# A change to a kernel

A Trainium2 kernel in raw Bass. Each change is traced through the code before it is run; then its result is given, and at the end why.

## The inputs

From the reference program:

~~~python
D_MODEL = 1024
BATCH = 1
SEQ = 512
DEPTH = 2
DEC_BATCH = 8
DEC_SEQ = 1
PAST_LEN = 4096
PAGE_SIZE = 128
N_MIXERS = 2
N_ML = (DEPTH + 1) // 2
N_GD = DEPTH // 2
N_MEM = 256
D_FF = 2816
FFN_RES = 0.5
EPS = 1e-6
ML_HEADS = 4
ML_DV = D_MODEL // ML_HEADS
ML_DQK = ML_DV // 2
ML_CHUNK = 64
ML_PROJ = 2 * ML_HEADS * ML_DQK + 2 * D_MODEL + 2 * ML_HEADS
GD_HEADS = 8
GD_DK = 128
GD_DV = D_MODEL // GD_HEADS
GD_CONV = 4
GD_CHUNK = 64
GD_QKV = 2 * GD_HEADS * GD_DK + GD_HEADS * GD_DV
GD_PROJ = GD_QKV + GD_HEADS * GD_DV + 2 * GD_HEADS
XA_HEADS = 4
XA_DH = D_MODEL // XA_HEADS
kernel_name = 'hybrid_mlstm_gdn_macaron_memory_step'
~~~

The reference program's inputs, by name, type and shape:

~~~text
x_prompt: float32 [1, 512, 1024]
x_sample: float32 [8, 1, 1024]
mem_prompt: float32 [1, 256, 1024]
cache_mem_k: float32 [2, 8, 256, 4, 256]
cache_mem_v: float32 [2, 8, 256, 4, 256]
state_mlstm_C: float32 [1, 8, 4, 128, 256]
state_mlstm_n: float32 [1, 8, 4, 128]
state_mlstm_m: float32 [1, 8, 4]
state_gdn_S: float32 [1, 8, 8, 128, 128]
state_gdn_conv: float32 [1, 8, 3, 3072]
g_ffn1: float32 [2, 1024]
ffn1_w_gate: float32 [2, 1024, 2816]
ffn1_w_up: float32 [2, 1024, 2816]
ffn1_w_down: float32 [2, 2816, 1024]
g_mix: float32 [2, 1024]
ml_w_in: float32 [1, 1024, 3080]
ml_b_i: float32 [1, 4]
ml_b_f: float32 [1, 4]
ml_g_head: float32 [1, 1024]
ml_w_out: float32 [1, 1024, 1024]
gd_w_in: float32 [1, 1024, 4112]
gd_conv_w: float32 [1, 4, 3072]
gd_a_log: float32 [1, 8]
gd_dt_bias: float32 [1, 8]
gd_g_out: float32 [1, 128]
gd_w_out: float32 [1, 1024, 1024]
g_xattn: float32 [2, 1024]
g_mem: float32 [2, 1024]
xa_w_q: float32 [2, 1024, 1024]
xa_w_k: float32 [2, 1024, 1024]
xa_w_v: float32 [2, 1024, 1024]
xa_w_o: float32 [2, 1024, 1024]
g_ffn2: float32 [2, 1024]
ffn2_w_gate: float32 [2, 1024, 2816]
ffn2_w_up: float32 [2, 1024, 2816]
ffn2_w_down: float32 [2, 2816, 1024]
g_final: float32 [1024]
~~~

## The kernel

This version passes the check below. Parts that the changes do not touch are left out, as marked.

~~~python
from contextlib import ExitStack, contextmanager
import concourse.bass as bass
from concourse import mybir
ALU = mybir.AluOpType
ACT = mybir.ActivationFunctionType
AX = mybir.AxisListType
F32 = mybir.dt.float32
F32R = mybir.dt.float32r
BF16 = mybir.dt.bfloat16
P = 128
D = 1024
KC = D // P
LP = 512
# ... lines 14 to 25 left out
MLH = 4
# ... lines 27 to 31 left out
class Own:
    def __init__(self, eng, sem):
        self.eng, self.sem, self.base, self.k, self.i, self.per = eng, sem, 0, 0, None, 0
    def link(self, ins):
        self.k += 1
        ins.then_inc(self.sem, 1)
        n = self.base + self.k
        self.eng.wait_ge(self.sem, n if self.i is None else self.i * self.per + n)
# ... lines 40 to 49 left out
        self.sem, self.n, self.at = sem, len(names), {x: k + 1 for k, x in enumerate(names)}
        assert len(self.at) == self.n
        self.told = 0
    def done(self, ins, *name, r=0):
        assert self.told % self.n + 1 == self.at[name], (name, self.told)
        self.told += 1
        ins.then_inc(self.sem, 1)
    def wait(self, eng, *name, r=0):
        eng.wait_ge(self.sem, r * self.n + self.at[name])
def halves(ap):
    return ap.rearrange("p (a b) -> p a b", a=2)
def program(nc, a, o):
    with ExitStack() as ctx:
# ... lines 63 to 79 left out
        sq = sb("sq", [P, 2, T])
# ... lines 81 to 90 left out
        mhalf = sb("mhalf", [P, 128])
# ... lines 92 to 113 left out
        NP = FC
# ... lines 115 to 137 left out
        M = ctx.enter_context(nc.psum_tensor("M", [P, 4, 512], F32))
# ... lines 139 to 168 left out
        dve_own = sem("dve_own")
# ... lines 170 to 186 left out
            p.per_tile = 2 if kind == "down" else 1
# ... lines 188 to 205 left out
        def ffn(which, l, gain_after):
# ... lines 207 to 213 left out
            def down(i, j):
# ... lines 215 to 230 left out
        ML_QK, ML_V, ML_O = [phase(name, "proj", 8, KC, by4(cols_src(a["ml_w_in"][0][:, at * P:(at + 8) * P])),
# ... lines 232 to 234 left out
        ML_OUT = out_proj("ml_out", a["ml_w_out"][0], "g_xattn:0", 0)
# ... lines 236 to 267 left out
        pm = put("pm", [P, 24, T])
# ... lines 269 to 276 left out
        ml_t8 = put("ml_t8", [P, 12, 64])
# ... lines 278 to 285 left out
        ml_y_hi = nc.alloc_sbuf_tensor_at("ml_y_hi", [P, KC, T], F32R, offset=base)
        ml_y_lo = nc.alloc_sbuf_tensor_at("ml_y_lo", [P, KC, T], F32R, offset=base + 8 * T * 4)
# ... lines 288 to 364 left out
        def rhs_of(ph):
            if ph.kind == "down":
                return None, None
            if ph.name == "ml_out":
                return ml_y_hi, ml_y_lo
# ... lines 370 to 373 left out
            if ph.kind == "memkv":
                return memg_hi, memg_lo
            return xg_hi, xg_lo
        def pe_unit(pe, ph, j, i, extra=None, apart=True):
# ... lines 378 to 383 left out
            first, last = (j % 2 == 0, j % 2 == 1) if ph.per_tile == 2 else (True, True)
            pe.wait_ge(w_split, i * 4 + (u + 1))
            if first and not (tau < 2 and isinstance(i, int) and i == 0):
                pe.wait_ge(acc_free, i * (4 // ph.per_tile) + (tau - 1))
            sides = range(1 if ph.kind == "memkv" else 2)
# ... lines 389 to 392 left out
            for n, (k, these) in enumerate(order):
                wh = w_hi[:, slot, k * P:(k + 1) * P]
                wl = w_lo[:, slot, k * P:(k + 1) * P]
                begin, end = first and k == 0, last and k == ph.kn - 1
                if extra and n * ph.kn % len(order) == 0:
                    extra(n * ph.kn // len(order))
                for h in these:
                    if ph.kind == "memkv":
                        out, m = ACC[:, 2 * pair, 0:NMEM], slice(0, NMEM)
                    else:
                        out, m = ACC[:, 2 * pair + h, 0:TH], slice(h * TH, h * TH + TH)
                    xh = hid_hi[k0 + k][:, m] if ph.kind == "down" else hi[:, k0 + k, m]
                    xl = hid_lo[:, k0 + k, m] if ph.kind == "down" else lo[:, k0 + k, m]
# ... lines 406 to 414 left out
        def pe_norm_bc(pe, r):
            pe.wait_ge(nrm_pow, r + 1)
            for g in range(NTG):
# ... lines 418 to 424 stand in the diff
                    if j == 1 and k == 3 and r is not None:
                        pe_norm_bc(pe, r)
                    if j == 0 and r is not None:
# ... lines 428 to 433 stand in the diff
                        second()
                    if k == 5 and j in mid:
                        mid[j]()
                if j in before:
# ... lines 438 to 444 stand in the diff
                assert ph.units == 8
                for j in range(4):
# ... lines 447 to 452 stand in the diff
                            mid[4 + j]()
                    pe_unit(pe, ph, j, 1, extra)
            elif ph.units > 4:
                with pe.Fori(1, ph.units // 4) as i:
                    for j in range(4):
                        pe_unit(pe, ph, j, i)
        def sp_phase(sp, ph, first=True, others=True, after={}):
            def unit(i, j):
                u = ph.u0 + j
                if not (isinstance(i, int) and u + 4 * i < 4):
                    sp.wait_ge(w_split, i * 4 + (u - 3))
                if ph.kind == "down" and isinstance(i, int) and i == 0:
                    Q.sp_room(sp, ph.ff, j)
                sp.dma_start(raw[:, j, 0:ph.kn * P].rearrange("p (k c) -> p k c", c=P), ph.src(i, j)).then_inc(w_in[j], 16)
                if isinstance(i, int) and 4 * i + j in after:
# ... lines 468 to 486 left out
        def dve_split(dve, ph, i, j, d):
# ... lines 488 to 492 left out
        def split_next(split, eng, ph, j):
            q = ph.next
            u = q.u0 + j - 2
            n = q.kn * P
            s = j % 2
            if split is act_split:
                eng.wait_ge(w_in[j - 2], 16 * (u // 4 + 1))
                eng.wait_ge(mm_done, u - 1)
                eng.activation(w_hi[:, s, 0:n], raw[:, j - 2, 0:n], ACT.Copy).then_inc(w_hi_done, 1)
            else:
                eng.wait_ge(w_hi_done, u + 1)
                eng.tensor_tensor(w_lo[:, s, 0:n], raw[:, j - 2, 0:n], w_hi[:, s, 0:n].bitcast(F32),
                                  ALU.subtract).then_inc(w_split, 1)
        def act_chunk(act, c, res, gain, ready):
# ... lines 507 to 511 left out
            else:
# ... lines 513 to 516 left out
                act.activation(sq[:, c % 2, :], x[:, c, :], ACT.Square).then_inc(sq_done, 1)
# ... lines 518 to 521 left out
        def pool_chunks(pool, res):
            for c in range(1, KC):
# ... lines 524 to 526 left out
                pool.tensor_tensor(ssq[:], ssq[:], sq[:, c % 2, :], ALU.add).then_inc(ssq_added, 1)
            pool_power(pool, res)
        def pool_power(pool, res):
            pool.wait_ge(nrm_ms, res + 1)
            pool.tensor_tensor(rtok[:], msq[:], mhalf[0:TG, 0:NTG], ALU.pow).then_inc(nrm_pow, 1)
# ... lines 532 to 543 left out
        def act_phase(act, ph, after={}, first_write=None, first={}):
# ... lines 545 to 572 left out
        def conv_silu(act, q):
# ... lines 574 to 576 left out
            act.activation(gp[:, CONV[q], 0:LP], sq[:, q % 2, 0:LP], ACT.Silu).then_inc(cv_silu, 1)
            if q < 16:
                if q == 0:
                    act.wait_ge(nrm_tok, GD_K.norm + 1)
                if q >= 2:
                    gd_pe.wait(act, "sq", q - 2)
                act.wait_ge(cv_silu, q + 1)
                gd_act.done(act.activation(sqb(q), gp[:, CONV[q], 0:LP], ACT.Square), "sq", q)
        def dve_phase(dve, own, ph, after={}, first={}):
# ... lines 586 to 588 left out
            def step(i, j, last):
                if first and 4 * i + j in first:
                    first[4 * i + j]()
                unit_step(i, j, last)
                if after and 4 * i + j in after:
                    after[4 * i + j]()
            def conv_step(i, j, last):
# ... lines 596 to 604 left out
                split_ahead(dve_split, dve, ph, i, j, last)
# ... lines 606 to 608 left out
                own.link(dve.tensor_scalar(sq[:, s, 0:LP], tmp[:, s, 0:LP], w(0), None, ALU.mult))
                for tap in (1, 2, 3):
                    ins = dve.scalar_tensor_tensor(sq[:, s, 0:LP], tmp[:, s, tap:tap + LP], w(tap), sq[:, s, 0:LP],
                                                   ALU.mult, ALU.add)
                    if tap < 3:
                        own.link(ins)
                    else:
                        ins.then_inc(cv_acc, 1)
            def unit_step(i, j, last):
# ... lines 618 to 624 stand in the diff
                pair = t % 2
                dve.wait_ge(mm_done, i * 4 + (ph.u0 + j + 1))
                tau1 = ph.t0 + t + 1
                if ph.res is not None:
                    c = 2 * i + t if ph.per_tile == 2 else 4 * i + t
                    y = acc_of(pair)
                    if ph.kind == "down":
# ... lines 632 to 637 left out
                elif ph.kind == "q":
# ... lines 639 to 648 left out
                elif ph.kind in ("proj", "projz"):
                    to = {"proj": pm, "projz": gp}[ph.kind]
                    n = i * 4 + (ph.n0 + j)
                    dst = to[:, bass.ds(n, 1), :].rearrange("p o (a b) -> p (o a) b", a=2)
                    dve.tensor_tensor(dst, acc_of(pair), halves(R[:]), ALU.mult).then_inc(acc_free, 1)
                elif ph.kind == "memkv":
# ... lines 655 to 660 stand in the diff
                step_no_split(step, dve, ph, 0, 0)
                for j in range(1, 4):
                    step(0, j, its == 1)
                start = 1
# ... lines 665 to 682 left out
        def split_ahead(split, eng, ph, i, j, last):
            if skip_split[0]:
                return
            if not last or j < 2:
                split(eng, ph, i, j, 2)
            elif ph.next is not None:
                split_next(split, eng, ph, j)
# ... lines 690 to 697 left out
        def steps(name, names):
            return Steps(sem(name), [n if isinstance(n, tuple) else (n,) for n in names])
# ... lines 700 to 783 left out
        def dve_setup(dve, own):
# ... lines 785 to 794 left out
            def squares(c):
                dve.wait_ge(sq_done, c + 1)
                if c > 1:
                    dve.wait_ge(ssq_added, c - 1)
                dve.tensor_tensor(ssq[:], ssq[:], sq[:, c % 2, :], ALU.add).then_inc(ssq_added, 1)
# ... lines 800 to 813 left out
        def act_setup(act):
# ... lines 815 to 820 left out
            def squares(c):
                if c > 2:
                    act.wait_ge(ssq_added, c - 2)
                act.activation(ssq[:] if c == 0 else sq[:, c % 2, :], x[:, c, :], ACT.Square).then_inc(sq_done, 1)
# ... lines 825 to 865 left out
        class Quads:
# ... lines 867 to 971 left out
            def pe_pair(self, pe, f, u, i=None):
# ... lines 973 to 975 left out
                last = u == NP - 1
# ... lines 977 to 1010 left out
            def high(self, act, ph, u, group):
                f = ph.ff
                if group == "57":
                    act.wait_ge(q_sum, self.summed(f, u, "57"))
                elif group == "63":
                    act.wait_ge(q_sum, self.summed(f, u, "3"))
                else:
                    self.raw_wait(act, f, u)
                if group == "4" and u >= 4:
                    act.wait_ge(q_mm, self.made(f, u - 2, "4"))
                elif group == "2":
                    act.wait_ge(q_mm, self.made(f, u - 1, "4"))
                elif group != "4" and u >= 3:
                    act.wait_ge(q_mm, max(self.made(f, u - 1, name) for name in group))
                elif group == "12":
                    act.wait_ge(w_split, ph.u0 + 4)
                    act.wait_ge(mm_done, ph.u0 + 1)
                elif group != "4" or u == 3:
                    act.wait_ge(mm_done, ph.u0 + 4)
                act.activation(self.part(u, group, 0), self.source(u, group), ACT.Copy).then_inc(q_high, 1)
            def low(self, dve, ph, u, group):
                dve.wait_ge(q_high, self.split(ph.ff, u, group))
                dve.tensor_tensor(self.part(u, group, 1), self.source(u, group), self.part(u, group, 0).bitcast(F32),
                                  ALU.subtract).then_inc(q_split, 1)
# ... lines 1035 to 1217 left out
            def silu(self, act, f, u, t):
# ... lines 1219 to 1222 left out
                act.activation(sq[:, t], sq[:, t], ACT.Silu).then_inc(silu_done, 1)
# ... lines 1224 to 1388 left out
        def act_mem(act, own, l, ready):
            def squares():
                ready()
                act.wait_ge(at_in, 16 * (l + 1))
                for m in range(MT):
                    ins = act.activation(memT[:].rearrange("p c m -> p (c m)")[:, m * D:(m + 1) * D], memN[:, m, :],
                                         ACT.Square, accum_out=macc[:, m:m + 1])
                at_act.done(ins, "msq")
# ... lines 1397 to 1401 left out
            def high():
                at_dve.wait(act, "memT", r=l)
                for c in range(KC):
                    ins = act.activation(memg_hi[:, c, :], memT[:, c, :], ACT.Copy, scale=gcol(f"g_mem:{l}", c))
                at_act.done(ins, "memhi")
            return {1: squares, 2: scaled, 4: high}
        def dve_mem(dve, own, l):
            def mean():
                at_act.wait(dve, "msq", r=l)
                at_dve.done(dve.tensor_scalar(macc, macc, 1.0 / D, EPS, ALU.mult, ALU.add), "ms")
# ... lines 1412 to 1414 left out
            def low():
                at_act.wait(dve, "memhi", r=l)
                for c in range(KC):
                    ins = dve.scalar_tensor_tensor(memg_lo[:, c, :], memT[:, c, :], gcol(f"g_mem:{l}", c),
                                                   memg_hi[:, c, :].bitcast(F32), ALU.mult, ALU.subtract)
                at_dve.done(ins, "memlo")
            return {1: mean, 4: to_sbuf, 5: low}
        def pool_mem(pool, l):
            at_dve.wait(pool, "ms", r=l)
# ... lines 1424 to 1504 left out
        def pe_attn(pe, l, phs):
# ... lines 1506 to 1535 left out
            for h in range(XH):
# ... lines 1537 to 1546 left out
                if h > 0:
                    at_dve.wait(pe, "yl", h - 1, r=l)
# ... lines 1549 to 1573 left out
        def act_attn(act, own, l):
# ... lines 1575 to 1580 left out
            def high(h):
                at_pe.wait(act, "o", h, r=l)
                at_act.done(act.activation(ay_hi[:, 2 * h:2 * h + 2, 0:LP], M[:, 2:4, :], ACT.Copy), "yh", h)
# ... lines 1584 to 1598 left out
            at_pe.wait(act, "y8", r=l)
# ... lines 1600 to 1638 left out
        def dve_attn(dve, own, l):
            def lo(h):
                at_act.wait(dve, "yh", h, r=l)
                at_dve.done(dve.tensor_tensor(ay_lo[:, 2 * h:2 * h + 2, 0:LP], M[:, 2:4, :],
                                              ay_hi[:, 2 * h:2 * h + 2, 0:LP].bitcast(F32), ALU.subtract), "yl", h)
# ... lines 1644 to 1647 left out
            def normed(h):
                at_act.wait(dve, "e", h, r=l)
                own.link(dve.reciprocal(rd4, den4))
                at_dve.done(dve.tensor_tensor(pr[:], pr[:], rd4.unsqueeze(2).to_broadcast([P, TB, NMEM]), ALU.mult), "pn", h)
            bound(0)
            dve_v_low(dve, l, 0)
            normed(0)
            dve_v_low(dve, l, 1)
            bound(1)
            def low(h):
                at_act.wait(dve, "pT", h, r=l)
                at_dve.done(dve.tensor_tensor(prT_lo[:], ACC[:, 0:2, :], prT_hi[:].bitcast(F32), ALU.subtract), "pl", h)
            for h in range(XH - 1):
                low(h)
                normed(h + 1)
# ... lines 1663 to 1665 left out
            low(XH - 1)
            at_pe.wait(dve, "pv", NS - 1, r=l)
            at_dve.done(dve.tensor_copy(o8n.rearrange("p (a b) -> p a b", a=2), ACC[0:NS, 2:4, :]), "o8")
            at_act.wait(dve, "y8", r=l)
# ... lines 1670 to 1673 left out
        ml_pe = steps("ml_pe", ["gates", "n0", "small"]
                      + [("vT", 0), ("kT", 0), ("kT", 1), ("vT", 1), ("vT", 2), ("kT", 2), ("kT", 3), ("vT", 3), ("hs", 1, 0),
                         ("vT", 4), ("hs", 1, 1), "n8", ("vT", 5), ("st", 0), "k8", ("vT", 6), ("st", 1), "mrow"]
                      + [("vT", 7), ("S", 0), ("hs", 2, 0), ("num", 0), ("st", 2), ("hs", 2, 1), ("nsq", 0), ("S", 1),
                         ("hs", 0, 0), ("num", 1), ("rb", 0), ("hs", 0, 1), ("nsq", 1), ("S", 2),
                         ("hs", 3, 0), ("num", 2), ("rb", 1), ("hs", 3, 1), ("nsq", 2), ("S", 3), ("num", 3), ("rb", 2), "nsq8"]
                      + [("nsq", 3), "v8", ("rb", 3)]
                      + [("out", h, q) for h in ML_UPD for q in range(2)])
# ... lines 1682 to 1696 stand in the diff
        ml_cin = [sem(f"ml_cin{h}") for h in range(MLH)]
        ml_cout = [sem(f"ml_cout{h}") for h in range(MLH)]
        ml_rows = sem("ml_rows")
        ml_pc = sem("ml_pc")
        ml_out = sem("ml_out")
        class MLstm:
# ... lines 1703 to 1709 left out
            rt = keep[:, 236:252]
# ... lines 1711 to 1717 left out
            g4 = slice(0, MLH)
# ... lines 1719 to 1728 left out
            def sq(self):
# ... lines 1730 to 1753 left out
            def pe_hooks(self, pe):
# ... lines 1755 to 1826 left out
                def outputs(h):
                    if h == 0:
                        ml_act.wait(pe, "vN", 7)
                    else:
                        ml_dve.wait(pe, "ms", h - 1)
# ... lines 1832 to 1850 left out
                def sample_sums():
                    ml_dve.wait(pe, "sq8")
                    ml_pe.done(pe.matmul(M[:, 3, 64:128], ones[:], ml_t8[:, 8, :], start=True, stop=True), "nsq8")
                q = {0: lambda: (value_rows(7), scores(0)), 1: lambda: (outputs(0), state(2, 4, 2))}
                for h in range(1, MLH):
                    q[2 * h] = lambda h=h: (self.squares(pe, h - 1), scores(h))
                    q[2 * h + 1] = lambda h=h: (outputs(h), self.spread(pe, h - 1), sample_sums() if h == MLH - 1 else None)
                low = {2 * n + 2: lambda h=h: self.state_query(pe, h, 1) for n, h in enumerate((2, 0, 3))}
                return {2: lambda: ml_pe.done(pe_gates(pe, 0), "gates"), 7: small_rows}, v, q, low
            def state_query(self, pe, h, e):
                pe.wait_ge(ml_cin[h], 16 * (1 + h // 3))
                at = 16 * [2, 0, 1, 3][h] + e * NS
                for b in range(NS):
                    mm = pe.matmul(M[:, 3, at + b:at + b + 1], self.C_one(h, b)[:, e * P:(e + 1) * P],
                                   pm[:, h, LP + b:LP + b + 1], start=True, stop=True)
                ml_pe.done(mm, "hs", h, e)
            def squares(self, pe, h):
                halved = h < MLH - 1
                if halved:
                    ml_pool.wait(pe, "sa", h)
                else:
                    ml_act.wait(pe, "sq", h)
                for b in range(TB):
                    for e in range(1 if halved else 2):
                        mm = pe.matmul(M[:, 3, 4 + b:5 + b], self.sq()[:, e * TB + b], ones[:, 0:1],
                                       start=e == 0, stop=halved or e == 1)
                ml_pe.done(mm, "nsq", h)
            def spread(self, pe, h):
                ml_pool.wait(pe, "rt", h)
                for b in range(TB):
                    r = self.by_head(self.rt, h)[:, b:b + 1]
# ... lines 1882 to 1895 stand in the diff
                    h, q = ML_UPD[n // 2], n % 2
                    if q == 0:
                        ml_act.wait(pe, "Ud", n // 2)
                    if n >= 2:
                        ml_dve.wait(pe, "C", ML_UPD[n // 2 - 1], q)
                    elif n == 0:
                        ml_act.wait(pe, "v8")
                    for k in range(2):
                        b = 4 * q + 2 * k
                        mm = pe.matmul(M[:, 2 * q + k, :], self.k8[:, h * P:(h + 1) * P],
# ... lines 1906 to 1914 stand in the diff
                    ml_dve.wait(act, "graw")
                    own.link(act.activation(rw[2][g], rw[0][g], ACT.Identity, bias=small[g, 0:1]))
                    own.link(act.activation(rw[3][g], rw[1][g], ACT.Abs, bias=small[g, 1:2]))
# ... lines 1918 to 1931 left out
                def weights_keys():
# ... lines 1933 to 1936 left out
                    ml_act.done(act.activation(pm[:, 4:8, :], pm[:, 4:8, :], ACT.Copy, scale=float(P) ** -0.5), "ksc")
# ... lines 1938 to 1963 left out
                def squares(h):
                    ml_pe.wait(act, "num", h)
                    if h > 0:
                        ml_pe.wait(act, "nsq", h - 1)
                    ml_act.done(act.activation(self.sq(), M[:, 0:2, :].rearrange("p e (b t) -> p (e b) t", b=TB), ACT.Square), "sq", h)
# ... lines 1969 to 1984 left out
                first = {2 * h + 1: lambda h=h: squares(h) for h in range(MLH)}
                q = {0: lambda: values(7), 1: lambda: (states(1), load_first(), weights(1)),
                     2: lambda: (store_states(), self.gate(act, 0)), 3: lambda: (load_last(), weights(2)),
                     4: lambda: (self.gate(act, 1), self.high(act, 0)), 5: lambda: weights(3),
                     6: lambda: (self.gate(act, 2), self.high(act, 1))}
                return qk, v, q, first
            def gate(self, act, h):
                act.wait_ge(acc_free, ML_O.t0 + 2 * h + 2)
                z = pm[:, 16 + 2 * h:18 + 2 * h, :]
                ml_act.done(act.activation(z, z, ACT.Sigmoid), "sig", h)
            def high(self, act, h):
                if h < MLH - 2:
                    ml_pool.wait(act, "y", h)
                else:
                    ml_dve.wait(act, "y", h)
                ml_pe.wait(act, "S", MLH - 1 if h > 0 else 1)
# ... lines 2001 to 2014 stand in the diff
                h = ML_UPD[n]
                if n == 0:
                    ml_act.wait(act, "v8")
# ... lines 2018 to 2026 left out
            def dve_hooks(self, dve, own):
                g = self.g4
                v2 = lambda ap: ap.rearrange("p (a b) -> p a b", a=2)
                t8 = lambda n: ml_t8[:, n, 0:32].rearrange("p (h b) -> p h b", h=MLH)
# ... lines 2031 to 2075 left out
                def sample_norm():
                    ml_act.wait(dve, "ksc")
                    own.link(dve.tensor_tensor(t8(0), self.n0T, wi, ALU.mult))
                    own.link(dve.tensor_tensor(t8(1), pm[:, 4:8, LP:T], wk, ALU.mult))
                    own.link(dve.tensor_tensor(t8(2), t8(0), t8(1), ALU.add))
                    own.link(dve.tensor_tensor(t8(9), pm[:, 0:4, LP:T], pm[:, 4:8, LP:T], ALU.mult))
                    own.link(dve.tensor_tensor(t8(3), pm[:, 0:4, LP:T], t8(2), ALU.mult))
                    own.link(dve.tensor_tensor(self.emT, self.emT, self.emT, ALU.mult))
                    ml_dve.done(dve.tensor_copy(ml_t8[:, 4, 0:32].rearrange("p (b h) -> p h b", h=MLH), t8(2)), "n")
                def sample_norm_two():
                    ml_pe.wait(dve, "n8")
                    h4 = lambda ap: ap.rearrange("p (h b) -> p h b", h=MLH)
                    own.link(dve.tensor_tensor(t8(0), em, em, ALU.mult))
                    own.link(dve.tensor_copy(ml_t8[:, 7, 16:32], M[:, 3, 0:16]))
                    own.link(dve.tensor_copy(t8(1), h4(M[:, 3, 64:96])))
                    own.link(dve.tensor_tensor(t8(1), t8(1), t8(1), ALU.mult))
                    own.link(dve.tensor_tensor(t8(5), t8(1), t8(0), ALU.max))
                    own.link(dve.tensor_scalar(t8(5), t8(5), EPS, None, ALU.mult))
                    own.link(dve.tensor_tensor(t8(1), h4(M[:, 3, 96:128]), wk, ALU.mult))
# ... lines 2095 to 2106 left out
                def copied(h):
                    ml_act.wait(dve, "sq", h)
                    ml_dve.done(dve.tensor_copy(pm[:, 8 + 2 * h:10 + 2 * h, 0:LP], M[:, 0:2, :]), "cp", h)
                qk = {0: lambda: dve_gates(dve, gm_hi, gm_lo, 0), 2: raw_rows, 4: rows_one, 5: rows_two, 7: columns}
                v = {1: lambda: (keys(0), keys(1)), 3: lambda: (keys(2), keys(3), masked(0)), 4: sample_norm, 5: sample_norm_two,
# ... lines 2112 to 2120 stand in the diff
                n, e = self.by_head(self.nk, h), self.by_head(self.emT, h)
                if h < MLH - 1:
                    c = [2, 0, 3][h]
                    own.link(dve.tensor_copy(ml_t8[:, 7, 16 * c:16 * c + 16], M[:, 3, 16 * h + 16:16 * h + 32]))
                own.link(dve.tensor_copy(n, M[:, 3, 0:4]))
                own.link(dve.tensor_tensor(n, n, n, ALU.mult))
                own.link(dve.tensor_tensor(n, n, e, ALU.max))
                own.link(dve.tensor_scalar(n, n, EPS, None, ALU.mult))
                ml_dve.done(dve.scalar_tensor_tensor(n, M[:, 3, 4:8], 1.0 / 256, n, ALU.mult, ALU.add), "ms", h)
            def normed(self, dve, h):
                ml_pe.wait(dve, "rb", h)
                for c in (2 * h, 2 * h + 1):
                    n = pm[:, 8 + c, 0:LP]
                    ins = dve.scalar_tensor_tensor(n, n, gcol("ml_g_head:0", c), M[:, 2, :], ALU.mult, ALU.mult)
                ml_dve.done(ins, "n", h)
            def sample_outputs(self, dve, own):
                t8 = lambda n: ml_t8[:, n, 0:32].rearrange("p (h b) -> p h b", h=MLH)
                heb = lambda n: ml_t8[:, n, :].rearrange("p (h e b) -> p h e b", h=MLH, e=2)
                v8 = pm[:, 8:16, LP:T].rearrange("p (h e) b -> p h e b", e=2)
                own.link(dve.tensor_tensor(heb(6), v8, t8(1).unsqueeze(2).to_broadcast([P, MLH, 2, NS]), ALU.mult))
                own.link(dve.tensor_tensor(heb(7), heb(7), self.SB[:, :, 0:8].unsqueeze(2).to_broadcast([P, MLH, 2, NS]), ALU.mult))
                own.link(dve.tensor_tensor(ml_t8[:, 7, :], ml_t8[:, 7, :], ml_t8[:, 6, :], ALU.add))
                ml_dve.done(dve.tensor_tensor(ml_t8[:, 8, :], ml_t8[:, 7, :], ml_t8[:, 7, :], ALU.mult), "sq8")
            def dve(self, dve, own):
                t8 = lambda n: ml_t8[:, n, 0:32].rearrange("p (h b) -> p h b", h=MLH)
                heb = lambda n: ml_t8[:, n, :].rearrange("p (h e b) -> p h e b", h=MLH, e=2)
                cb = lambda n: ml_t8[:, n, :].rearrange("p (c b) -> p c b", b=NS)
                last = MLH - 1
                def gated(h):
                    ml_act.wait(dve, "sig", h)
# ... lines 2151 to 2163 stand in the diff
                own.link(dve.tensor_tensor(cb(0), cb(0), pm[:, 16:24, LP:T], ALU.mult))
                ml_pe.wait(dve, "v8")
                own.link(dve.tensor_copy(ml_y_hi[:, :, LP:T], cb(0)))
# ... lines 2167 to 2176 stand in the diff
                    ml_pe.wait(dve, "out", h, q)
                    for b in range(4 * q, 4 * q + 4):
                        c = self.C_one(h, b)
                        ins = dve.scalar_tensor_tensor(c, c, self.SB[:, h, b:b + 1],
# ... lines 2181 to 2187 left out
            def pool(self, pool, own):
                def added(h):
                    ml_act.wait(pool, "sq", h)
                    ml_pool.done(pool.tensor_tensor(self.sq()[:, 0:TB], self.sq()[:, 0:TB], self.sq()[:, TB:2 * TB], ALU.add), "sa", h)
                def roots(h):
                    ml_dve.wait(pool, "ms", h)
                    ml_pool.done(pool.tensor_tensor(self.by_head(self.rt, h), self.by_head(self.nk, h), mhalf[:, 0:4], ALU.pow), "rt", h)
                def gated(h):
                    ml_act.wait(pool, "sig", h)
                    ml_dve.wait(pool, "n", h)
                    z = pm[:, 16 + 2 * h:18 + 2 * h, 0:LP]
                    ml_pool.done(pool.tensor_tensor(z, z, pm[:, 8 + 2 * h:10 + 2 * h, 0:LP], ALU.mult), "y", h)
                def low(h):
                    ml_act.wait(pool, "yh", h)
                    c = slice(2 * h, 2 * h + 2)
                    ml_pool.done(pool.tensor_tensor(ml_y_lo[:, c, 0:LP], pm[:, 16 + 2 * h:18 + 2 * h, 0:LP],
                                                    ml_y_hi[:, c, 0:LP].bitcast(F32), ALU.subtract), "yl", h)
# ... lines 2205 to 2207 left out
                gated(0)
                roots(1)
                low(0)
                added(2)
# ... lines 2212 to 2219 stand in the diff
            for k in range(KC):
                for h in range(2):
                    out, m = M[:, 2 + h - n, 0:TH], slice(h * TH, h * TH + TH)
                    pe.matmul(out, hi[:, k, :], xg_hi[:, k, m], start=k == 0, stop=False)
# ... lines 2224 to 2232 left out
        MLX = MLstm()
# ... lines 2234 to 2236 left out
        gd_pe = steps("gd_pe", ["cs", ("sq", 0), ("sq", 1), "gates"] + [("sq", q) for q in range(2, 8)] + ["small"]
                      + [("sq", q) for q in range(8, 12)] + [("gb", 0, 0), ("gb", 0, 1), ("kk", 0, 0), ("sq", 12), ("sq", 13),
                                                             ("kk", 0, 1), ("sq", 14), ("sq", 15), ("qk", 0, 0), ("qk", 0, 1)]
# ... lines 2240 to 2252 left out
        gd_act = steps("gd_act", [("sq", q) for q in range(6)] + ["lg"] + [("sq", q) for q in (6, 7)] + ["rse"]
                       + [("sq", q) for q in range(8, 10)] + ["lnk"] + [("sq", q) for q in range(10, 13)] + ["kd"]
                       + [("y", 0), ("dt", 0, 0), ("dt", 0, 1)] + [("sq", q) for q in range(13, 16)]
                       + [x for c in range(1, TB) for x in [("y", c), ("dt", c, 0), ("dt", c, 1)]] + ["cs8", "s8", "p8", "k8"]
                       + ["z", ("v", 0)] + [("cv", n) for n in range(3)] + [(s, 0, g) for s in ("Y5", "Y6") for g in G2]
                       + [x for c in range(TB) for x in ([("v", c + 1)] if c < TB - 1 else []) + [("uu", c, g) for g in G2]
                          + ([("yh", c - 1)] if 0 < c < TB - 1 else [])
                          + ([("Y5", c + 1, g) for g in G2] if c < TB - 1 else []) + [("o", c, g) for g in G2]
                          + [("fsq", c, g) for g in G2] + ([("yh", c - 1)] if c == TB - 1 else []) + [("sr", c)]
                          + ([("Y6", c + 1, g) for g in G2] if c < TB - 1 else [])]
                       + [("u8", 0), "sq8", ("yh", TB - 1), "fr8", ("u8", 1)] + [("Ud", n) for n in range(4)])
        gd_dve = steps("gd_dve", ["cst", "graw", "rows", "kn", "small", "gt", ("dg", 0, 0), ("dg", 0, 1), "ntg", ("nt", 0), "qn", ("qk", 0)]
# ... lines 2265 to 2267 left out
                       + [x for c in range(TB - 1) for x in
                          [(s, c if s == "s" else c + 1, g) for s in ("kd", "s", "X5", "XT5") for g in G2] + [("ms", c), ("fr", c)]
# ... lines 2270 to 2272 left out
                       + [("u8", 0), ("ms", TB - 1), ("fr", TB - 1), ("u8", 1)]
                       + [("n", TB - 1, g) for g in G2] + ["ms8", ("y", TB - 1), "y8", ("s", TB - 1, 0), ("s", TB - 1, 1)]
# ... lines 2275 to 2289 left out
        class Gdn:
# ... lines 2291 to 2304 left out
            t8 = keep[:, 888:952].rearrange("p (h b) -> p h b", b=NS)
# ... lines 2306 to 2337 left out
            def sp(self, sp):
# ... lines 2339 to 2374 left out
                gd_dve.wait(sp, "y8")
# ... lines 2376 to 2390 left out
            def pe_prepare(self, pe):
# ... lines 2392 to 2400 left out
                def sums(q):
                    gd_act.wait(pe, "sq", q)
# ... lines 2403 to 2607 left out
            def second_half(self, pe):
                gd_dve.wait(pe, "y", TB - 1)
                gd_dve.wait(pe, "y8")
            def outer(self, pe, h):
                n = UPDATES.index(h)
                gd_act.wait(pe, "Ud", n // 2)
                if n < 2:
                    gd_dve.wait(pe, "s", TB - 1, 1)
                else:
                    gd_dve.wait(pe, "S8", UPDATES[n - 2])
                for k in range(2):
                    mm = pe.matmul(M[:, 2 * (n % 2) + k, :], k8t[:, h * P:(h + 1) * P],
                                   Ud[:, (n // 2) % 2, 4 * k:4 * k + 4, (n % 2) * P:(n % 2 + 1) * P],
                                   start=True, stop=True)
                gd_pe.done(mm, "out", h)
# ... lines 2623 to 2673 left out
            def act(self, act, own):
# ... lines 2675 to 2693 left out
                def high(c):
                    for g in G2:
                        gd_dve.wait(act, "n", c, g)
                    gd_act.done(act.activation(gy_hi[:, :, ts(c)], gp[:, 24:32, ts(c)], ACT.Copy), "yh", c)
# ... lines 2698 to 2711 left out
                def root(c):
                    gd_dve.wait(act, "ms", c)
# ... lines 2714 to 2754 left out
                gd_dve.wait(act, "ms8")
# ... lines 2756 to 2758 left out
                gd_dve.wait(act, "y8")
# ... lines 2760 to 2772 left out
            def dve_prepare(self, dve, own):
# ... lines 2774 to 2798 left out
                def key_norms():
                    gd_pe.wait(dve, "sq", 7)
# ... lines 2801 to 2816 left out
                def query_norms():
                    gd_pe.wait(dve, "sq", 15)
# ... lines 2819 to 2910 left out
            def dve(self, dve, own):
# ... lines 2912 to 2955 left out
                def means(c):
                    gd_pe.wait(dve, "fs", c)
                    at = slice(c * GH, (c + 1) * GH)
                    gd_dve.done(dve.scalar_tensor_tensor(self.rs[:, at], ACC[:, 1, 0:GH], 1.0 / P, self.qn[:, at],
                                                         ALU.mult, ALU.add), "ms", c)
# ... lines 2961 to 2964 left out
                def normed(c):
                    gd_pool.wait(dve, "oz", c)
                    for g in G2:
                        gd_pe.wait(dve, "fb", c, g)
                        y = gp[:, 24 + 4 * g:28 + 4 * g, ts(c)]
                        gd_dve.done(dve.scalar_tensor_tensor(y, y, gain, self.four(ACC[:, 2 * g + 1, :]), ALU.mult, ALU.mult),
                                    "n", c, g)
# ... lines 2972 to 3019 left out
                gd_dve.done(dve.tensor_scalar(self.gs8, ACC[:, 2, 64:128], 1.0 / P, EPS, ALU.mult, ALU.add), "ms8")
                gd_act.wait(dve, "yh", c)
# ... lines 3022 to 3029 left out
                gd_dve.done(dve.tensor_tensor(gy_lo[:, :, LP:T], y, gy_hi[:, :, LP:T].bitcast(F32), ALU.subtract), "y8")
                state(c)
            def pool(self, pool, own):
# ... lines 3033 to 3036 left out
                gd_act.wait(pool, "sq", 15)
# ... lines 3038 to 3067 left out
                def low(c):
                    gd_act.wait(pool, "yh", c)
                    t = slice(c * P, (c + 1) * P)
                    gd_pool.done(pool.tensor_tensor(gy_lo[:, :, t], gp[:, 24:32, t], gy_hi[:, :, t].bitcast(F32), ALU.subtract),
                                 "y", c)
# ... lines 3073 to 3083 left out
        GDX = Gdn()
# ... lines 3085 to 3136 left out
        def pool_final(pool, res):
            for c in range(1, KC):
# ... lines 3139 to 3141 left out
                pool.tensor_tensor(ssq[:], ssq[:], sq[:, c % 2, :], ALU.add).then_inc(ssq_added, 1)
            pool.wait_ge(nrm_ms, NRES + 1)
            pool.tensor_tensor(rfin[:, 0:TB + 1], rfin[:, 0:TB + 1], mhalf[:, 0:TB + 1], ALU.pow).then_inc(nrm_pow, 1)
# ... lines 3145 to 3162 left out
        def pe_attention(pe, l, phs):
# ... lines 3164 to 3169 left out
            pe_phase(pe, phs[3], mid={0: lambda: at_dve.wait(pe, "yl", XH - 1, r=l)})
# ... lines 3171 to 3187 left out
        def _(sp):
            sp_setup(sp)
            sp_phase(sp, FF10[0], others=False)
            MLX.sp_early(sp)
            Q.sp(sp, FF10[0])
            sp_phase(sp, FF10[1])
            for ph in (ML_QK, ML_V, ML_O):
                sp_phase(sp, ph)
            sp_phase(sp, ML_OUT)
# ... lines 3197 to 3199 left out
            for ph in FF20 + FF11:
                sp_phase(sp, ph)
                if ph.kind == "gateup":
# ... lines 3203 to 3217 left out
            MLX.sp_end(sp)
            GDX.sp_end(sp)
        @block.tensor
        def _(pe):
            pe_setup(pe)
            for ph in FF10:
                if ph.kind == "gateup":
                    Q.pe(pe, ph, True)
                else:
                    pe_phase(pe, ph)
# ... lines 3228 to 3237 stand in the diff
                    Q.pe(pe, ph)
                else:
                    pe_phase(pe, ph)
            k, q, v, z = GDX.pe_prepare(pe)
            pe_phase(pe, GD_K, mid=k)
            pe_phase(pe, GD_Q, mid=q)
            pe_phase(pe, GD_V, mid=v)
            pe_phase(pe, GD_Z, mid=z)
            GDX.pe(pe)
            mid, low = GDX.pe_rows(pe)
            pe_phase(pe, GD_OUT, mid=mid, low=low, second=lambda: GDX.second_half(pe))
            pe_attention(pe, 1, XA1)
            for ph in FF21:
                if ph.kind == "gateup":
                    Q.pe(pe, ph)
                else:
                    pe_phase(pe, ph)
            pe_final(pe)
        @block.scalar
        def _(act):
# ... lines 3258 to 3260 left out
            for ph in FF10:
                if ph.kind == "gateup":
# ... lines 3263 to 3265 left out
            qk, v, g, first = MLX.act_hooks(act, own)
            act_phase(act, ML_QK, after=qk)
            act_phase(act, ML_V, after=v)
            act_phase(act, ML_O, after=g, first=first)
            MLX.act(act, own)
            act_phase(act, ML_OUT, after=MLX.act_out(act))
# ... lines 3272 to 3275 left out
            for ph in FF20 + FF11:
                if ph.kind == "gateup":
# ... lines 3278 to 3289 left out
            for ph in FF21:
                if ph.kind == "gateup":
# ... lines 3292 to 3380 left out
~~~

## The check

Each version is built for the chip and then run in the instruction-level simulator with its race detector on. The run must end, and the outputs must be finite and agree with the reference within bounds. A version can fail by a data race, a semaphore race, a deadlock, NaN or inf, wrong values, a read of memory that it has not written, or a refusal by the build. The simulator fills memory that was never written with NaN and refuses most reads of bytes that still belong to an earlier tile. The race detector takes semaphore waits and drains, with what follows from them, as order. Queue order serves between TensorE's matmuls and transposes, except in the row-tile case below; on another engine it does not order a compute instruction's write after an earlier compute instruction's read, whatever the distance. It also counts as data races, when nothing orders them, two engines on one PSUM bank and 32-partition quadrant, reads included; two matmuls from different row tiles of one tiling mode into one bank and quadrant; and two Pool instructions in which different Q7 cores both read or both write the same 16 partitions, the cores being counted from each operand's start partition. A wait on an engine's compute instruction covers its earlier compute instructions. Most reads of SBUF or PSUM bytes last written under another tensor's name are refused, padding included.

## Change 1, to the kernel above

~~~diff
--- before.py
+++ after.py
@@ -418,7 +418,7 @@
                 out = M[:, 1, g * TG:(g + 1) * TG] if g < 4 else M[:, 2, 0:TG]
                 mm = pe.matmul(out, rtok[:, g:g + 1].to_broadcast([TG, P]), ident[0:TG, 0:TG], start=True, stop=True)
             mm.then_inc(nrm_bc, 1)
-        def pe_phase(pe, ph, before={}, mid={}, low={}, second=None):
+        def pe_phase(pe, ph, before={}, mid={}, low={}, second=None, at={}):
             r = ph.norm
             for j in range(4):
                 def extra(k, j=j):
@@ -428,6 +428,8 @@
                         pe.wait_ge(xg_ready, KC * r + k + 1)
                     if ph.kind == "down" and j < 2:
                         pe.wait_ge(hid_ready, FC * ph.ff + FH * j + k + 1)
+                    if (j, k) in at:
+                        at[j, k]()
                     if k == 2 and j in low:
                         low[j]()
                     if 2 * k == ph.kn and j == 0 and second:
@@ -438,7 +440,7 @@
                     before[j]()
                 if ph.kind == "down" and j % 2 == 0:
                     pe.wait_ge(q_post, Q.post(ph.ff, NP - 1, "12" if j == 0 else "21"))
-                pe_unit(pe, ph, j, 0, extra, not (j == 0 and (r is not None or 0 in mid and not second) or j < 2 and ph.kind == "down"))
+                pe_unit(pe, ph, j, 0, extra, not (j == 0 and (r is not None or (0 in mid or (0, 4) in at) and not second) or j < 2 and ph.kind == "down"))
                 if j == 0 and r is not None:
                     pe_norm_tok(pe, r)
             if before or mid:
@@ -447,6 +449,8 @@
                     if 4 + j in before:
                         before[4 + j]()
                     def extra(k, j=j):
+                        if (4 + j, k) in at:
+                            at[4 + j, k]()
                         if k == 2 and 4 + j in low:
                             low[4 + j]()
                         if k == 5 and 4 + j in mid:
@@ -618,7 +622,8 @@
                 if ph.kind == "conv":
                     conv_step(i, j, last)
                     return
-                split_ahead(dve_split, dve, ph, i, j, last)
+                if not (isinstance(i, int) and 4 * i + j in late):
+                    split_ahead(dve_split, dve, ph, i, j, last)
                 if ph.per_tile == 2 and j % 2 == 0:
                     return
                 t = j // 2 if ph.per_tile == 2 else j
@@ -655,6 +660,7 @@
                     to = kT if ph.n0 == 0 else vT
                     dve.tensor_copy(to[:, 4 * i + j, :], ACC[:, 2 * pair, 0:NMEM]).then_inc(acc_free, 1)
             looped = ph.kind in ("proj", "projz") and its > 1 and not after
+            late = {7} if ph is ML_O else {}
             if ph.norm is not None:
                 split_ahead(dve_split, dve, ph, 0, 0, its == 1)
                 dve_norm(dve, own, ph.norm)
@@ -1682,15 +1688,15 @@
         ml_act = steps("ml_act", ["lnf", "rse", "ex", "ksc", ("vN", 0), ("vN", 1), ("vN", 2), ("vN", 3), ("vN", 4), ("W", 0),
                                   ("vN", 5), ("vN", 6), ("stc", 0), "mrow", ("vN", 7)]
                        + [("sq", 0), ("stc", 1), ("W", 1), ("sig", 0), ("sq", 1), ("W", 2), ("sig", 1), ("yh", 0), ("sq", 2), ("W", 3),
-                          ("sig", 2), ("yh", 1), ("sq", 3), ("sig", 3), "v8", "r8", ("yh", 2), ("yh", 3)]
+                          ("sig", 2), ("yh", 1), ("sq", 3), ("sig", 3), ("yh", 2), "v8", ("yh", 3)]
                        + [("Ud", n) for n in range(MLH)])
         ml_dve = steps("ml_dve", ["graw", "rows", "sb", ("kw", 0), ("kw", 1), ("kw", 2), ("kw", 3), ("dg", 0), "n", "n8", "k8"]
                        + [("PT", 0), ("dg", 1), ("cp", 0), ("PT", 1), ("ms", 0), ("dg", 2), ("cp", 1), ("n", 0),
                           ("PT", 2), ("ms", 1), ("dg", 3), ("cp", 2), ("n", 1), ("PT", 3), ("ms", 2), "sq8", ("cp", 3), ("n", 2)]
-                       + [("ms", 3), ("y", 2), "ms8", "y8", ("n", 3), ("y", 3), ("yl", 3)]
+                       + ["ms8", ("ms", 3), ("y", 2), "y8", ("n", 3), ("y", 3), ("yl", 2), ("yl", 3)]
                        + [("C", h, q) for h in ML_UPD for q in range(2)])
         ml_pool = steps("ml_pool", [("sa", 0), ("rt", 0), ("sa", 1), ("y", 0), ("rt", 1), ("yl", 0), ("sa", 2), ("y", 1), ("rt", 2),
-                                    ("yl", 1), ("rt", 3), ("yl", 2)])
+                                    ("yl", 1), "r8", ("rt", 3)])
         ml_ld = sem("ml_ld")
         ml_mb_st = sem("ml_mb_st")
         ml_mb = [sem(f"ml_mb{h}") for h in range(MLH)]
@@ -1882,14 +1888,13 @@
                     mm = pe.matmul(M[:, 2, b * P:(b + 1) * P], r.to_broadcast([P, P]), ident[:], start=True, stop=True)
                 ml_pe.done(mm, "rb", h)
             def pe(self, pe):
-                self.squares(pe, MLH - 1)
                 ml_dve.wait(pe, "cp", MLH - 1)
                 for c in range(KC):
                     mm = pe.transpose(M[0:NS, c // 4, (c % 4) * P:(c % 4 + 1) * P], pm[:, 8 + c, LP:T], ident[:])
                 ml_pe.done(mm, "v8")
                 ml_dve.wait(pe, "n", MLH - 2)
                 self.spread(pe, MLH - 1)
-                ml_pool.wait(pe, "yl", MLH - 2)
+                ml_pool.wait(pe, "yl", 1)
                 ml_dve.wait(pe, "y8")
             def pe_updates(self, pe):
                 def outer(n):
@@ -1906,9 +1911,8 @@
                                        ml_Ud[:, (n // 2) % 2, b:b + 2, :].rearrange("k b e -> k (b e)"), start=True, stop=True)
                     ml_pe.done(mm, "out", h, q)
                 u = {n + 1: lambda n=n: outer(n) for n in range(4)}
-                u[0] = lambda: ml_dve.wait(pe, "yl", MLH - 1)
                 u.update({n: lambda n=n: outer(n) for n in (5, 6, 7)})
-                return u, {5: lambda: outer(4)}
+                return u, {5: lambda: outer(4)}, {(0, 2 * h): lambda h=h: ml_dve.wait(pe, "yl", h) for h in (2, 3)}
             def act_hooks(self, act, own):
                 g = self.g4
                 def gate_logs():
@@ -2001,14 +2005,11 @@
                 ml_act.done(act.activation(ml_y_hi[:, 2 * h:2 * h + 2, 0:LP], pm[:, 16 + 2 * h:18 + 2 * h, 0:LP], ACT.Copy), "yh", h)
             def act(self, act, own):
                 self.gate(act, MLH - 1)
+                self.high(act, MLH - 2)
                 ml_pe.wait(act, "v8")
                 ml_act.done(act.activation(ml_v8t[:].rearrange("p (a b) -> p a b", a=2), M[0:NS, 0:2, :], ACT.Copy), "v8")
-                ml_dve.wait(act, "ms8")
-                ml_act.done(act.activation(ml_t8[:, 11, 0:32], ml_t8[:, 10, 0:32], ACT.Sqrt), "r8")
-                self.high(act, MLH - 2)
                 self.high(act, MLH - 1)
                 ml_dve.wait(act, "yl", MLH - 1)
-                ml_pool.wait(act, "yl", MLH - 2)
                 self.diagonal(act, 0)
                 act.wait_ge(ml_out, 16 * 2)
             def diagonal(self, act, n):
@@ -2112,9 +2113,10 @@
                      6: sample_keys}
                 first = {2 * h: lambda h=h: probs(h) for h in range(MLH)}
                 first.update({2 * h + 1: lambda h=h: copied(h) for h in range(MLH)})
+                first[7] = lambda: (copied(MLH - 1), self.normed(dve, MLH - 2), self.sample_means(dve, own), self.means(dve, own, MLH - 1))
                 q = {0: lambda: masked(1), 2: lambda: (self.means(dve, own, 0), masked(2)), 3: lambda: self.normed(dve, 0),
                      4: lambda: (self.means(dve, own, 1), masked(3)), 5: lambda: self.normed(dve, 1),
-                     6: lambda: (self.means(dve, own, 2), self.sample_outputs(dve, own)), 7: lambda: self.normed(dve, 2)}
+                     6: lambda: (self.means(dve, own, 2), self.sample_outputs(dve, own))}
                 return qk, v, q, first
             def means(self, dve, own, h):
                 ml_pe.wait(dve, "nsq", h)
@@ -2151,13 +2153,13 @@
                     ml_dve.wait(dve, "n", h)
                     z = pm[:, 16 + 2 * h:18 + 2 * h, 0:LP]
                     ml_dve.done(dve.tensor_tensor(z, z, pm[:, 8 + 2 * h:10 + 2 * h, 0:LP], ALU.mult), "y", h)
-                self.means(dve, own, last)
+                def low(h):
+                    ml_act.wait(dve, "yh", h)
+                    c = slice(2 * h, 2 * h + 2)
+                    ml_dve.done(dve.tensor_tensor(ml_y_lo[:, c, 0:LP], pm[:, 16 + 2 * h:18 + 2 * h, 0:LP],
+                                                  ml_y_hi[:, c, 0:LP].bitcast(F32), ALU.subtract), "yl", h)
                 gated(last - 1)
-                own.link(dve.tensor_copy(ml_t8[:, 9, :], M[:, 3, 64:128]))
-                own.link(dve.tensor_tensor(t8(10), heb(9)[:, :, 0, :], heb(9)[:, :, 1, :], ALU.add))
-                ml_dve.done(dve.scalar_tensor_tensor(t8(10), t8(10), 1.0 / 256, t8(5), ALU.mult, ALU.add), "ms8")
-                ml_act.wait(dve, "r8")
-                own.link(dve.reciprocal(t8(11), t8(11)))
+                ml_pool.wait(dve, "r8")
                 own.link(dve.tensor_tensor(heb(0), heb(7), t8(11).unsqueeze(2).to_broadcast([P, MLH, 2, NS]), ALU.mult))
                 own.link(dve.tensor_tensor(cb(0), cb(0), self.gain.unsqueeze(2).to_broadcast([P, KC, NS]), ALU.mult))
                 ml_act.wait(dve, "sig", last)
@@ -2167,10 +2169,16 @@
                 ml_dve.done(dve.tensor_tensor(ml_y_lo[:, :, LP:T], cb(0), ml_y_hi[:, :, LP:T].bitcast(F32), ALU.subtract), "y8")
                 self.normed(dve, last)
                 gated(last)
-                z = pm[:, 16 + 2 * last:18 + 2 * last, 0:LP]
-                ml_act.wait(dve, "yh", last)
-                c = slice(2 * last, 2 * last + 2)
-                ml_dve.done(dve.tensor_tensor(ml_y_lo[:, c, 0:LP], z, ml_y_hi[:, c, 0:LP].bitcast(F32), ALU.subtract), "yl", last)
+                low(last - 1)
+                low(last)
+                split_next(dve_split, dve, ML_O, 3)
+            def sample_means(self, dve, own):
+                t8 = lambda n: ml_t8[:, n, 0:32].rearrange("p (h b) -> p h b", h=MLH)
+                heb = lambda n: ml_t8[:, n, :].rearrange("p (h e b) -> p h e b", h=MLH, e=2)
+                ml_pe.wait(dve, "nsq8")
+                own.link(dve.tensor_copy(ml_t8[:, 9, :], M[:, 3, 64:128]))
+                own.link(dve.tensor_tensor(t8(10), heb(9)[:, :, 0, :], heb(9)[:, :, 1, :], ALU.add))
+                ml_dve.done(dve.scalar_tensor_tensor(t8(10), t8(10), 1.0 / 256, t8(5), ALU.mult, ALU.add), "ms8")
             def dve_updates(self, dve):
                 def update(n):
                     h, q = ML_UPD[n // 2], n % 2
@@ -2212,8 +2220,9 @@
                 gated(1)
                 roots(2)
                 low(1)
+                ml_dve.wait(pool, "ms8")
+                ml_pool.done(pool.tensor_tensor(ml_t8[:, 11, 0:32], ml_t8[:, 10, 0:32], mhalf[:, 0:32], ALU.pow), "r8")
                 roots(3)
-                low(2)
         def pe_gates(pe, n):
             pe.wait_ge(g_split, n + 1)
             hi, lo = (gm_hi, gm_lo) if n == 0 else (gg_hi, gg_lo)
@@ -3228,10 +3237,10 @@
             qk, v, g, low = MLX.pe_hooks(pe)
             pe_phase(pe, ML_QK, mid=qk)
             pe_phase(pe, ML_V, mid=v)
-            pe_phase(pe, ML_O, mid=g, low=low)
+            pe_phase(pe, ML_O, mid=g, low=low, at={(7, 6): lambda: MLX.squares(pe, MLH - 1)})
             MLX.pe(pe)
-            mid, low = MLX.pe_updates(pe)
-            pe_phase(pe, ML_OUT, mid=mid, low=low)
+            mid, low, at = MLX.pe_updates(pe)
+            pe_phase(pe, ML_OUT, mid=mid, low=low, at=at)
             pe_attention(pe, 0, XA0)
             for ph in FF20 + FF11:
                 if ph.kind == "gateup":
~~~

### Trace

1. Hunks in order.
- `pe_phase` gains `at={}`. Both `extra` closures call `at[...]`, keyed (unit, k). The `apart` argument also tests `(0, 4) in at`.
- `unit_step` skips `split_ahead` for units in `late`, which is `{7}` for ML_O.
- Step lists: in `ml_act`, `r8` goes and `("yh",2)` precedes `v8`. In `ml_dve`, `ms8` moves before `("ms",3)` and `("yl",2)` is added. In `ml_pool`, `("yl",2)` goes and `r8` enters.
- `pe` loses `squares(3)` and waits pool `yl` 1. `pe_updates` drops `u[0]` and adds waits at (0,4) and (0,6).
- ACT runs `high(2)` before `v8` and has no Sqrt.
- DVE `first[7]` becomes copied(3), normed(2), `sample_means`, means(3), and `q[7]` goes. `dve` gets `low(2)`, `low(3)` and a closing `split_next`.
- Pool computes `r8` by pow and loses `low(2)`.
- ML_O gets `at={(7, 6): squares(3)}`; this touches PSUM M bank 3.

2. Do the step lists match the calls, since `done` asserts the order?
- ACT: sq3 (`first[7]`), sig3, yh2, v8, yh3, then Ud. Matches.
- DVE: after[6] gives ms2 and sq8. `first[7]` gives cp3, n2, ms8, ms3. `dve` gives y2, y8, n3, y3, yl2, yl3. Matches `... "sq8", ("cp",3), ("n",2)` + `["ms8", ("ms",3), ("y",2), "y8", ("n",3), ("y",3), ("yl",2), ("yl",3)]`.
- Pool: yl1, r8, rt3. Matches.
- PE: `q[7]` gives num3, rb2, nsq8 at k = 5, then nsq3 at k = 6, then v8, rb3. Matches `"nsq8"] + [("nsq", 3), "v8", ("rb", 3)]`. No assertion fires.

3. Is the late split sound? For unit 7 (i=1, j=3, last), the skipped call would have been `split_next(dve_split, dve, ML_O, 3)`. The same call now ends `dve`. It waits `w_hi_done`, then writes `w_lo[:, 1]` and increments `w_split`. PE's ML_OUT unit 0 needs the count of the j=2 split only, and unit 1 needs the late one. DVE reaches the late split after yl3, which needs yh3 from ACT. ACT's yh3 needs y3, v8 and S3, none of them from ML_OUT. The count order of `w_split` is unchanged. `late` is bound before any step runs. This closes.

4. Can the new chain deadlock? PE in unit 7, k = 5: outputs(3) waits ms2, spread(2) waits rt2, and sample_sums waits sq8, none of which needs DVE's `first[7]`. At k = 6 PE waits `ml_act` sq3. ACT's `first[7]` waits num3 and nsq2, both already issued by PE. DVE's `first[7]` waits sq3, rb2, nsq8, nsq3; PE reaches each without waiting for DVE's unit 7. ACT's high(2) waits y2, which DVE gives after unit 7 and sig2. Then v8 on PE waits cp3. `r8` on Pool waits ms8, and Pool's earlier work (y1, rt2, yl1) needs n1, ms2 and yh1 only. DVE waits r8 after y2. No cycle appears.

5. Are the ML_OUT operands ready? PE waits pool yl1 for chunks 0–3 and y8 for the sample columns. At (0,4) it waits yl2 (chunks 4, 5), at (0,6) yl3 (chunks 6, 7). The `apart` argument is False for j = 0 because (0,4) is in `at` and `second` is None. The body of `order` is left out; with `(k, these)` covering both sides per k, `extra(4)` precedes k = 4. `low(2)` waits yh2, which waited y2, so chunk writes follow their reads.

6. Is the new Pool instruction legal? `tensor_tensor(ml_t8[:, 11, 0:32], ml_t8[:, 10, 0:32], mhalf[:, 0:32], ALU.pow)` has SBUF operands only, all 128 partitions, and `mhalf` is [P, 128]. ms8 orders the read, and DVE waits r8 before `t8(11)`. This closes.

7. Which accesses to PSUM M bank 3 moved? `squares(3)` writes `M[:, 3, 4 + b:5 + b]`, that is columns 4–7 in all four quadrants. Before the change it ran in `pe`, and DVE ran `self.means(dve, own, last)`, whose first line is `ml_pe.wait(dve, "nsq", h)`, ahead of the copy from `M[:, 3, 64:128]`. So the copy came after nsq3. Now `sample_means` opens with `ml_pe.wait(dve, "nsq8")` and reads `M[:, 3, 64:128]`, and means(3) with its nsq3 wait stands after it.

8. Does anything order nsq3 against that copy? One direction: DVE waits nsq8, whose position is one before nsq3, so nsq3 need not be complete. Its earlier waits in `first[7]` are sq3 and rb2, both no later. `mm_done` of unit 7 is waited for only in `unit_step`, after `first`.
The other direction: PE at (7,6) executes `ml_act.wait(pe, "sq", h)` with h = 3. ACT's sq3 waits num3 and nsq2, nothing of DVE's ms8 or n2. PE waits nothing from DVE between sq8 (inside sample_sums) and cp3 in `MLX.pe`. Thus the four columns of matmuls (two each) into bank 3 and the DVE read of bank 3 have no order either way.

9. Do disjoint columns save it? The columns are 4–7 against 64–127, but the Trainium skill's PSUM page states that two engines on one bank and 32-partition quadrant collide even at disjoint columns. The check counts that as a race. Both accesses cover partitions 0–127.
The timing is also near: both sides start from ACT's sq3, DVE with copied(3) and normed(2) before its copy, PE with matmuls at k = 6. Whatever the actual times, no wait separates them.

10. Other bank 3 and bank 2 accesses: means(3) reads `M[:, 3, 0:8]` after nsq3, and PE's next writes are v8 (banks 0, 1, after cp3) and rb3 (bank 2, after n2). These are ordered.

11. Weighing. The step lists, the late split, the Pool operand and the dependency chain hold. The unordered pair in bank 3, PE's nsq3 against DVE's copy in `sample_means`, stands on every schedule, as printed lines show both waits. The forecast is a data race of the PSUM bank kind.

Verdict before the run: it fails with a data race (chance of passing: 4 in 100).

### Result

The version failed with a data race.

~~~text
PsumBankConflict: PSUM bank conflict (core 0): PE WRITE(M) and the earlier DVE READ(M) both use PSUM bank 7, partitions 0-31, and nothing orders them: the earlier instruction is DVE instruction #488 and engine PE is only synchronized with DVE instructions through #484.
Prior Instruction I-20299 : DVE TensorCopy wait:S[ml_pe]>=44 out=[dt.float32@ml_t8_96_set+576:[[768, 128], [1, 64]]] in=[dt.float32@M_set+1600:[[2048, 128], [1, 64]]]  update:S[dve_own]++1
Current Instruction I-4330 :  PE Matmult wait:S[ml_act]>=28 out=[dt.float32@M_set+1540:[[2048, 128], [1, 1]]] in=[dt.float32@ones_set:[[128, 128], [1, 1]], dt.float32@tails_153_set+1280:[[11264, 128], [1, 128]]] start_tensor_calc=True stop_tensor_calc=False tile_size=(128, 128) tile_position=(0, 0) 
~~~

## Trying a fix

Step 8 found it. `ml_pe` 44 is nsq8, which DVE's `TensorCopy` from 1600, column 64 of bank 3, waits for; the `Matmult` at 1540, column 4, is nsq3, waiting only for `ml_act` 28, sq3. The copy must wait for nsq3, position 45.

~~~diff
--- before.py
+++ after.py
@@ -2176,5 +2176,5 @@
                 t8 = lambda n: ml_t8[:, n, 0:32].rearrange("p (h b) -> p h b", h=MLH)
                 heb = lambda n: ml_t8[:, n, :].rearrange("p (h e b) -> p h e b", h=MLH, e=2)
-                ml_pe.wait(dve, "nsq8")
+                ml_pe.wait(dve, "nsq", MLH - 1)
                 own.link(dve.tensor_copy(ml_t8[:, 9, :], M[:, 3, 64:128]))
                 own.link(dve.tensor_tensor(t8(10), heb(9)[:, :, 0, :], heb(9)[:, :, 1, :], ALU.add))
~~~

nsq3 follows nsq8 on the tensor queue, so the new wait covers both writes, and no later bank 3 write precedes ms3. No cycle arises: nsq3 needs sq3, which needs num3 and nsq2, none of them from DVE's `first[7]`. Step positions stay as they are. The remaining risk is a second fault behind this one, in left-out lines around the late split, the moved low parts or Pool's pow, whose result replaces square root and reciprocal. Chance of passing: 86 in 100.

The patched version passed the check.

The run confirms that a wait for `("nsq", 3)` orders the copy; the patched version was not run on a chip. The patch cures the fault and keeps the whole change. It gives up only the overlap of the copy with the `squares(3)` matmuls, and makes the wait in `self.means(dve, own, MLH - 1)` redundant. The code shows another place: a PE wait for `ms8` ahead of `squares(3)`. No run tested the other hunks alone.

## Why change 1 failed

The rule that decides the case comes from the PSUM page of the Trainium skill: two engines may not access one bank and quadrant at once, even at disjoint columns.

In the passing kernel `self.means(dve, own, last)` stood ahead of the same copy, and its wait for `("nsq", 3)` protected it.

On a chip an overlap would raise `PSUM_COLLISION` and can give wrong read data, by that page; not run there.

The trace in hindsight. Steps 7 to 9 decided it, and they hold.

Step 4 is false in "needs n1, ms2 and yh1 only": Pool's `gated(1)` also waits for `("sig", 1)`, and `added(2)`, which stands ahead of it, waits for `("sq", 2)`. Both precede `("yh", 1)` on ACT, so the absence of a cycle stands.

Step 5 rested in part on the left-out body of `order`. The patched version keeps `at`, the late split and the Pool pow, so the check accepts them there.

To carry over. When a PSUM read moves ahead of another step's wait, compare its remaining wait with the position of every matmul into that bank and quadrant, disjoint columns included: here 44 against 45. A later matmul is safe only if a wait on its own side puts it behind the read, or another wait on the reader's side covers it; here there was neither.
